# A change to a kernel

A Trainium2 kernel in raw Bass. Each change is traced through the code before it is run; then its result is given, and at the end why.

## The inputs

From the reference program:

~~~python
D_MODEL = 1024
BATCH = 1
SEQ = 512
DEPTH = 2
GRID_W = 64
CTX_LEN = 256
NORM_EPS = 1e-6
ROPE_BASE = 10000.0
N_MOD = 6
MLA_HEADS = 8
MLA_Q_LORA = 384
MLA_KV_LORA = 256
MLA_NOPE = 64
MLA_ROPE = 32
MLA_V = 64
MLA_WIDTH = MLA_HEADS * MLA_V
MLA_SCALE = (MLA_NOPE + MLA_ROPE) ** -0.5
ATTN_Q_BLOCK = 128
POOL_WINDOWS = (2, 4, 8, 16)
POOL_GROUPS = 4
POOL_GROUP_DIM = 128
POOL_WIDTH = POOL_GROUPS * POOL_GROUP_DIM
SWA_Q_HEADS = 8
SWA_KV_HEADS = 2
SWA_HEAD_DIM = 64
SWA_WINDOW = 128
SWA_BLOCK = 128
SWA_WIDTH = SWA_Q_HEADS * SWA_HEAD_DIM
SWA_SCALE = SWA_HEAD_DIM ** -0.5
N_BRANCHES = 3
IN_SPLITS = (MLA_Q_LORA, MLA_KV_LORA, MLA_ROPE, POOL_WIDTH, SWA_Q_HEADS * SWA_HEAD_DIM, SWA_KV_HEADS * SWA_HEAD_DIM, SWA_KV_HEADS * SWA_HEAD_DIM, N_BRANCHES * D_MODEL)
IN_OFFSETS = tuple(sum(IN_SPLITS[:j]) for j in range(len(IN_SPLITS) + 1))
IN_WIDTH = IN_OFFSETS[-1]
N_EXPERTS = 64
TOP_K = 8
N_GROUPS = 8
TOPK_GROUPS = 4
D_EXPERT = 256
D_SHARED = 256
~~~

The reference program's inputs, by name, type and shape:

~~~text
x: float32 [1, 512, 1024]
c: float32 [1, 1024]
ctx: float32 [1, 256, 1024]
c_ctx: float32 [1024]
w_mod: float32 [2, 1024, 6144]
b_mod: float32 [2, 6144]
g_mix: float32 [2, 1024]
g_ffn: float32 [2, 1024]
w_in: float32 [2, 1024, 5024]
g_mla_q: float32 [2, 384]
g_mla_kv: float32 [2, 256]
w_mla_uq: float32 [2, 384, 768]
w_mla_ukv: float32 [2, 256, 1024]
w_pool: float32 [2, 4, 128, 128]
pool_scale: float32 [2, 512]
swa_sink: float32 [2, 8]
w_br_mla: float32 [2, 512, 1024]
w_br_pool: float32 [2, 512, 1024]
w_br_swa: float32 [2, 512, 1024]
w_out: float32 [2, 1024, 1024]
w_router: float32 [2, 1024, 64]
router_bias: float32 [2, 64]
w_exp_gate: float32 [2, 64, 1024, 256]
w_exp_up: float32 [2, 64, 1024, 256]
w_exp_down: float32 [2, 64, 256, 1024]
w_sh_gate: float32 [2, 1024, 256]
w_sh_up: float32 [2, 1024, 256]
w_sh_down: float32 [2, 256, 1024]
g_final: float32 [1024]
~~~

## The kernel

This version passes the check below. Parts that the changes do not touch are left out, as marked.

~~~python
from contextlib import ExitStack
import concourse.bass as bass
from concourse import mybir
F32, F32R, BF16, I32 = mybir.dt.float32, mybir.dt.float32r, mybir.dt.bfloat16, mybir.dt.int32
ALU, ACT, AX = mybir.AluOpType, mybir.ActivationFunctionType, mybir.AxisListType
P = 128
D, DEPTH, SEQ, CTX = 1024, 2, 512, 256
DK = D // P
TOK = CTX + SEQ
NT, CT = TOK // P, CTX // P
EPS = 1e-6
QL, KVL, ROPE, POOLW, SWQ, SWKV = 384, 256, 32, 512, 512, 128
OFF_CQ, OFF_CKV, OFF_U, OFF_QS, OFF_KS, OFF_G = 0, 384, 672, 1184, 1696, 1952
HEADS, NOPE, VD, HD = 8, 64, 64, 64
MLA_SCALE, SWA_SCALE = (NOPE + ROPE) ** -0.5, HD ** -0.5
PIECES = 20
HALF = [2 + 2 * k for k in range(DK)]
GATE_PANELS = 3 * (D // 256)
E, DE, TOPK, GROUPS, KEEP = 64, 256, 8, 8, 4
# ... lines 20 to 25 left out
UNROLL = 4
# ... lines 27 to 29 left out
RING, SLOT = 3, 4096
NVEC = 73
V_B, V_GM, V_GF, V_PS, V_GQ, V_GKV = 0, 48, 56, 64, 68, 71
CONSTS = {}
# ... lines 34 to 39 left out
MASK, MASK2 = 640, 512
def active(l):
    return list(range(NT)) if l < DEPTH - 1 else list(range(CT, NT))
def max_blocks(l):
    return (len(active(l)) * P * TOPK + E * (P - 1)) // P
# ... lines 45 to 62 stand in the diff
            if not panels or all(q[0] != p for q in panels):
                panels.append([p, job])
            for q in panels:
                if q[0] == p:
                    q[1] = job
    def modulation(l, p, *between):
# ... lines 69 to 75 stand in the diff
            modulation(*rest.pop(0), *between)
        else:
            for kind, args, kw in between:
# ... lines 79 to 101 stand in the diff
        add("vec", l, drain="dve")
    for p in range(4):
        modulation(0, p)
    for l in range(DEPTH):
        A = active(l)
        for k in range(DK):
            add("h", l, k, drain=alt[k % 2])
        for c in range(2):
            add("ckv", l, c, drain="act", panel=("ckv", l))
        add("kr", l, drain="act", panel=("ckv", l))
        more_modulation(("rk", (l,), dict(drain="dve")))
        add("krp", l, drain="dve")
        for c in range(3):
            add("cq", l, c, drain="act", panel=("cq", l))
        more_modulation(("rq", (l,), dict(drain="dve")))
        for j in range(4):
            add("kn", l, j, drain=alt[j % 2], panel=("ukv", l))
        for t in range(NT):
            add("v", l, t, drain=alt[t % 2], panel=("ukv", l))
        more_modulation()
        for j in range(2):
            add("qr", l, j, drain="act", panel=("uq", l))
            add("qrp", l, j, drain="dve")
        for j in range(4):
            add("qn", l, j, drain=alt[j % 2], panel=("uq", l))
        attention(l, "m")
        add("ks", l, drain="act", panel=("ks", l))
        add("vs", l, drain="act", panel=("ks", l))
        add("ksp", l, drain="dve")
        for c in range(4):
            add("qs", l, c, drain="act", panel=[("qs", l), ("qs_high", l)])
            if c:
                add("qsp", l, c - 1, drain="dve")
        add("u", l, 0, drain="act", panel=("u", l))
        add("qsp", l, 3, drain="dve")
        for c in range(1, 4):
            add("u", l, c, drain="act", panel=("u", l))
        attention(l, "s")
        for g in range(4):
            add("pm", l, g, drain="dve", panel=("pm", l))
        for b in range(3):
            for n2 in range(DK // 2):
                jobs4 = [(k, (l, n2, b, c), dict(drain=e, panel=("merge", l, n2, b)))
# ... lines 145 to 155 left out
        for i, t in enumerate(A):
            add("o", l, t, drain="dve", panel=[("wo", l, 0), ("wo", l, 1)])
# ... lines 158 to 160 left out
        for t in A:
            add("r", l, t, drain="act", panel=("router", l))
        for i, t in enumerate(A):
            add("sg", l, t, drain="dve", panel=("shgu", l))
# ... lines 165 to 170 left out
                add("tab", l, drain="dve")
            for u in A[i - 1:i] + (A[-1:] if i == len(A) - 1 else []):
                add("sT", l, u, drain="act")
                add("sd", l, u, drain="act", panel=("shd", l))
        add("moe", l)
        for s in streams:
            add("bc", l, "gt2", s, drain="act")
        add("tail", l)
    return jobs, names, panels
def build(nc, x, c, ctx, c_ctx, w_mod, b_mod, g_mix, g_ffn, w_in, g_mla_q, g_mla_kv, w_mla_uq, w_mla_ukv, w_pool,
          pool_scale, swa_sink, w_br_mla, w_br_pool, w_br_swa, w_out, w_router, router_bias, w_exp_gate, w_exp_up,
          w_exp_down, w_sh_gate, w_sh_up, w_sh_down, g_final, consts, mask, rope_mla, rope_swa,
          choice, nobody, out):
    H = nc.dram_tensor("h_rows", [TOK + P, HROW], F32, kind="Internal").ap()
    ACC = [nc.dram_tensor(f"acc{i}", [TOK + P, D], F32, kind="Internal").ap() for i in range(2)]
    LISTS = [nc.dram_tensor(f"slot_list{l}", [P * LISTN, 1], I32, kind="Internal").ap() for l in range(DEPTH)]
    XS = nc.dram_tensor("x_saved", [TOK, D], F32, kind="Internal").ap()
    jobs, names, panels = make_plan()
    panel_no = {p[0]: n for n, p in enumerate(panels)}
    with ExitStack() as stack:
        def sb(name, n, dt=F32, rows=P):
            return stack.enter_context(nc.sbuf_tensor(name, [rows, n], dt))
        def sem(name):
            return stack.enter_context(nc.semaphore(name))
        start = {}
        def region(name, n):
# ... lines 197 to 202 left out
        K = region("region_k", 6336)
        VY = region("region_v", 6144)
        C = region("region_c", 4608)
        ring = region("ring", RING * SLOT)
# ... lines 207 to 211 left out
        ident = cst("ident")
# ... lines 213 to 220 left out
        scores = sb("scores", NT * E)
# ... lines 222 to 237 left out
        mx, nb = sb("mx", 4), sb("nb", 32)
        den, rden = sb("den", 16), sb("rden", 16)
# ... lines 240 to 253 left out
        hT = HT[:].rearrange("p (k n) -> p k n", k=DK)
        layer_vecs = [K[:, P * l:P * l + P] for l in range(DEPTH)]
        mask_in = K[:, P * DEPTH:P * DEPTH + MASK + MASK2]
        cqT = C[:, 0:2304].rearrange("p (c n) -> p c n", c=3)
# ... lines 258 to 264 stand in the diff
        kr = XA[0:32, 5376:6144]
        rb = Q[:, 0:1536].rearrange("p (c n) -> p c n", c=2)
        QT = Q[:].rearrange("p (h n) -> p h n", h=HEADS)
        KT = K[:, 0:6144].rearrange("p (h n) -> p h n", h=HEADS)
        V = VY[:, 0:3072].rearrange("p (t n) -> p t n", t=NT)
        Ym = VY[:, 3072:6144].rearrange("p (c n) -> p c n", c=4)
        cs_m = VY[:, 3072:4096].rearrange("p (a n) -> p a n", a=2)
        cs_s = VY[:, 0:1024].rearrange("p (a n) -> p a n", a=2)
        Ys = VY[:, 0:3072].rearrange("p (c n) -> p c n", c=4)
# ... lines 274 to 281 stand in the diff
        VS = K[:, 5568:6336].rearrange("p (t n) -> p t n", t=NT)
        U = K[:, 0:4 * UW].rearrange("p (c n) -> p c n", c=4)
        UT = K[:, 4 * UW:6 * UW].rearrange("p (c n) -> p c n", c=2)
        MG = K[:, 0:6144].rearrange("p (k n) -> p k n", k=DK)
        SG = C[:, 0:1536].rearrange("p (a n) -> p a n", a=2)
        mtmp = C[:, 1536:3072].rearrange("p (a n) -> p a n", a=2)
# ... lines 288 to 304 left out
        WSL = [K, VY, ring[:, 0:6144], ring[:, 6144:12288]]
        wgu = [w[:, 0:4096].rearrange("p (g k n) -> p g k n", g=2, k=DK) for w in WSL]
        WSL_r = [K_r, VY_r, ring_r[:, 0:6144], ring_r[:, 6144:12288]]
        wgu_lo = [w[:, 0:4096].rearrange("p (g k n) -> p g k n", g=2, k=DK) for w in WSL_r]
        wgu_hi = [v.rearrange("p (g k n) -> p g k n", g=2, k=2) for v in (
            HT_r[:, 2176:3200], HT_r[:, 3200:4224], HT_r[:, 4224:5248], Q_r[:, 5120:6144])]
# ... lines 311 to 318 stand in the diff
        s_con, s_vec, s_mask = sem("s_con"), sem("s_vec"), sem("s_mask")
        s_vecs = [sem(f"s_vecs{l}") for l in range(DEPTH)]
        s_panel = [sem(f"s_panel{i}") for i in range(RING)]
        filled = sem("filled")
        drained = {"act": sem("drained_act"), "dve": sem("drained_dve")}
        s_x, s_xs, s_xr = sem("s_x"), sem("s_xs"), sem("s_xr")
        s_csm, s_css = sem("s_csm"), sem("s_css")
        ssq_ready, var_ready, rstd_ready, xn_ready = sem("ssq_ready"), sem("var_ready"), sem("rstd_ready"), sem("xn_ready")
# ... lines 327 to 333 stand in the diff
        piece_high, piece_low = sem("piece_high"), sem("piece_low")
        q_stacked, k_stacked = [sem("q_high"), sem("q_low")], [sem("k_high"), sem("k_low")]
        u_zero, pooled = sem("u_zero"), sem("pooled")
        x_new, f_ready, s_h = sem("x_new"), sem("f_ready"), [sem("s_h0"), sem("s_h1")]
        w_ready, s_w = sem("w_ready"), [sem("s_w0"), sem("s_w1")]
        sh_silu, sh_ready, s_sh = sem("sh_silu"), sem("sh_ready"), [sem("s_sh0"), sem("s_sh1")]
        setup_dve, s_zero, tab_ready = sem("setup_dve"), sem("s_zero"), sem("tab_ready")
        s_turns = sem("s_turns")
        cT_zero = sem("cT_zero")
        s_row, s_hz, s_acc1, sink_neg = sem("s_row"), sem("s_hz"), sem("s_acc1"), sem("sink_neg")
        s_comb, combined, s_out = [sem(f"s_comb{i}") for i in range(NT)], sem("combined"), sem("s_out")
        s_gfin, fin_ready = sem("s_gfin"), sem("fin_ready")
        loops_done, layer_done = sem("loops_done"), sem("layer_done")
        L = [{n: sem(f"{n}_{l}") for n in ("wgu0", "wgu1", "wgu2", "wgu3", "wdn0", "wdn1", "wdn2", "wdn3",
# ... lines 348 to 351 left out
        s_choice, s_empty, placed = sem("s_choice"), sem("s_empty"), sem("placed")
        chain = {e: [sem(f"chain_{e}"), 0] for e in ("act", "dve", "pool")}
        def step(e, eng, ins):
            chain[e][1] += 1
            ins.then_inc(chain[e][0], 1)
            eng.wait_ge(chain[e][0], chain[e][1])
        def after(eng, *name):
            j = names[name]
            eng.wait_ge(drained[j.drain], j.count)
        def full(l, kind):
            return l < DEPTH - 1 or kind in ("ckv", "kr", "ks")
        def pview(ps, everything, rows=P):
# ... lines 364 to 366 left out
        def attn(l, br, i):
            t, h = active(l)[i // HEADS], i % HEADS
            if br == "m":
                return t, h, 0, [(0, 0, 512), (512, 512, 256)] if t >= CT else [(0, 0, CTX)]
            if t < CT:
                return t, h, 512, [(512, 0, CTX)]
# ... lines 373 to 378 stand in the diff
            return (HEADS * NT if l else 0) + i + 1
        def tile_no(l, br, t):
            return (2 * NT if l else 0) + (len(active(l)) if br == "s" else 0) + active(l).index(t)
        def column(l, which, s, k):
# ... lines 383 to 393 left out
        def sink_no(l, t):
            return (NT if l else 0) + active(l).index(t) + 1
        def loaded(eng, key):
# ... lines 397 to 399 left out
            eng.wait_ge(s_panel[n % RING], loads)
# ... lines 401 to 421 left out
        def split_now(kind, a):
            if kind == "S" and a[1] == "m" and 18 <= a[2] < 30:
                return [a[2] - 18]
            if kind in ("qs", "qsp"):
                return {1: [12, 13, 14, 15], 2: [16, 17, 18, 19]}.get(a[1], [])
            return []
# ... lines 428 to 438 left out
        def loop_end(eng):
            eng.drain().then_inc(loops_done, 1)
        @block.sync
        def _(sp):
# ... lines 443 to 454 left out
            sp.dma_start(XT[:, 0:CT, :], ctx[0].rearrange("(t p) d -> p t d", p=P)).then_inc(s_x, 16)
            sp.dma_start(XT[:, CT:NT, :], x[0].rearrange("(t p) d -> p t d", p=P)).then_inc(s_x, 16)
# ... lines 457 to 495 left out
            def load_panel(n):
                key, _ = panels[n]
                if n >= RING:
                    sp.wait_ge(filled, panels[n - RING][1].fill)
                for at, ks, src in panel_parts(key):
                    w = src.shape[2]
                    dst = ring[:, SLOT * (n % RING) + at:SLOT * (n % RING) + at + ks * w]
                    sp.dma_start(dst.rearrange("p (k n) -> p k n", k=ks), src).then_inc(s_panel[n % RING], 16)
# ... lines 504 to 515 left out
            for l in range(DEPTH):
# ... lines 517 to 520 left out
                sp.wait_ge(filled, names["yT", l, "m", NT - 1].fill)
                sp.dma_start(cs_s, rope_swa).then_inc(s_css, 16)
                load_until(("wo", l, 1))
                sp.wait_ge(filled, names["b", l, 3, 2, 1].fill)
                if l == 0:
                    sp.dma_start(XT[:, 0:CT, :], ctx[0].rearrange("(t p) d -> p t d", p=P)).then_inc(s_xr, 16)
                    sp.dma_start(XT[:, CT:NT, :], x[0].rearrange("(t p) d -> p t d", p=P)).then_inc(s_xr, 16)
                else:
                    sp.dma_start(XT[:, CT:NT, :], XS[CTX:TOK, :].rearrange("(t p) d -> p t d", p=P)).then_inc(s_xr, 16)
# ... lines 530 to 534 left out
                sp.wait_ge(filled, names["o", l, A[-1]].fill)
# ... lines 536 to 557 left out
                sp.wait_ge(filled, names["sd", l, A[-1]].fill)
# ... lines 559 to 582 left out
                else:
                    for i, t in enumerate(A):
                        sp.wait_ge(fin_ready, i + 1)
                        sp.dma_start(out[0, (t - CT) * P:(t - CT + 1) * P, :], XT[:, t, :]).then_inc(s_out, 16)
                    sp.wait_ge(s_out, 16 * len(A))
        @block.tensor
        def _(pe):
            mm = nc.tensor.matmul
            def panel(key):
# ... lines 592 to 610 left out
            def weights2(l, what, col, n):
                i0, per = {"ks": (0, 2), "qs": (4, 1), "u": (12, 1)}[what]
                pe.wait_ge(piece_low, PIECES * l + {"ks": 4, "qs": 12, "u": 20}[what])
                out_ = []
                for k in range(DK):
                    _, at, high = split_piece(l, i0 + k // per)
                    c = 256 * (k % 2) * (per - 1) + col
                    out_.append((high[:, c:c + n], ring_r[:, at + c:at + c + n]))
                return out_
            def turn(ps, tiles):
# ... lines 621 to 627 stand in the diff
                n_blocks = pe.value_load(tab[0:1, 2 * TABN:2 * TABN + 1], min_val=1, max_val=max_blocks(l))
                def turn_tokens(s, gathered):
                    pe.wait_ge(sl[f"gat{s}"], gathered)
                    v = xg[s][:, 0:D].rearrange("s (p k) -> s k p", k=DK)
                    turn(m_tr, [(k * P, v[:, k, :]) for k in range(DK)]).then_inc(sl["tr_done"], 1)
# ... lines 633 to 645 left out
                def turn_hidden(s, n):
                    pe.wait_ge(sl["h_ready"], n + 1)
                    hv = hb[:, s, :].rearrange("s (p c) -> s c p", c=2)
                    turn(m_h, [(cc * P, hv[:, cc, :]) for cc in range(2)]).then_inc(sl["hT_done"], 1)
# ... lines 650 to 653 left out
                with pe.Fori(0, max_turns(l) // UNROLL) as m:
                    with pe.If(UNROLL * m < n_blocks):
                        for r in range(UNROLL):
                            n, s, w, before = UNROLL * m + r + 1, (r + 1) % 2, (r + 1) % UNROLL, r
# ... lines 658 to 661 left out
                            with pe.If(n <= n_blocks):
                                pe.wait_ge(sl[f"wdn{before}"], 16 * (m + 1))
# ... lines 664 to 671 left out
                            with pe.If(n < n_blocks):
                                turn_hidden(s, n)
            pe.wait_ge(s_con, 16)
            fills = []
            for job in jobs:
# ... lines 677 to 684 stand in the diff
                    last = turn(ps, [(0, vecs[0:16, :])])
                elif kind == "vec":
                    pe.wait_ge(s_vecs[a[0]], 96)
                    last = turn(ps, [(0, layer_vecs[a[0]][0:NVEC, :])])
                elif kind == "modr":
# ... lines 690 to 709 left out
                elif kind in ("cq", "ckv", "kr"):
                    l = a[0]
                    col, width, key = {"cq": (0, 384, "cq"), "ckv": (0, 288, "ckv"), "kr": (256, 288, "ckv")}[kind]
# ... lines 713 to 750 left out
                elif kind == "S":
                    l, br, i = a
                    t, h, _, parts = attn(l, br, i)
# ... lines 754 to 766 left out
                    for at, key, n in parts:
                        if br == "m":
                            last = mm(ps[:, at:at + n], QT[0:96, h, t * P:t * P + P], KT[0:96, h, key:key + n], start=True, stop=True)
                            continue
                        for low in range(2):
# ... lines 772 to 804 stand in the diff
                    src = QS[a[1] % 2] if kind == "qsp" else KS
                    last = mm(ps[:, 0:SEQ], cst("perm16"), src[:, CTX:TOK], start=True, stop=True)
                elif kind == "vs":
                    w = weights2(a[0], "ks", SWKV, SWKV)
# ... lines 809 to 823 left out
                elif kind in ("g", "b"):
                    l, n2, b, cc = a
                    buf = panel(("merge", l, n2, b))
# ... lines 827 to 897 left out
                elif kind == "pos":
                    l, t = a
                    A = active(l)
                    pe.wait_ge(w_ready, A.index(t) + 1 + (NT if l else 0))
# ... lines 902 to 915 left out
                elif kind == "moe":
                    for before in fills[-3:]:
                        pe.wait_ge(drained[before.drain], before.count)
# ... lines 919 to 921 left out
                if job.drain:
                    last.then_inc(filled, 1)
        @block.scalar
        def _(act):
            A_ = nc.scalar.activation
            def copy(o, i):
                return A_(o, i, ACT.Copy)
            def copy_scaled(o, i, factor):
                return A_(o, i, ACT.Copy, scale=factor)
            def moe(l):
# ... lines 932 to 934 left out
                def tokens(s, count):
                    act.wait_ge(sl["tr_done"], count)
                    copy(xT_hi[s], m_tr.rearrange("p (k s) -> p k s", k=DK)).then_inc(sl["xgT_a"], 1)
                def weights_of(w, turns, before):
                    act.wait_ge(sl[f"wgu{w}"], 32 * turns)
                    for c in range(4):
                        if before is not None:
                            act.wait_ge(sl["gu_part"], 4 * before + c + 1)
                        copy(wgu_hi[c], wgu[w][:, :, 2 * c:2 * c + 2, :]).then_inc(sl["w_hi"], 1)
                def silu(s, count):
                    act.wait_ge(sl["gu_part"], 4 * count)
# ... lines 946 to 952 left out
                with act.Fori(0, max_turns(l) // UNROLL) as m:
                    with act.If(UNROLL * m < n_blocks):
                        for r in range(UNROLL):
# ... lines 956 to 962 left out
                            with act.If(n <= n_blocks):
                                act.wait_ge(sl["dn_done"], n)
                                act.wait_ge(sl[f"scat{1 - s}"], 16 * (UNROLL // 2 * m + r // 2 + 1))
                                copy(yb[:, 1 - s, 0:512], m_y[:, 0:512]).then_inc(sl["y_a"], 1)
            def weights_high(l, i):
                at = loaded(act, gate_key(l, i))
                if i == 0:
                    act.wait_ge(filled, names["yT", l, "s", NT - 1].fill)
                for k0, piece in gate_weights(i):
                    ins = copy(piece, ring[:, at + 256 * k0:at + 256 * k0 + piece.shape[1]])
                if gate_key(l, i)[3]:
                    ins = copy(ring_r[:, at + 3072:at + 4096], ring[:, at + 2048:at + 3072])
                ins.then_inc(w_high, 1)
            for job in jobs:
                kind, a, ps = job.kind, job.args, slot[job.slot] if job.drain else None
                mine = job.drain == "act"
                l = a[0] if a else 0
                last = None
                if kind == "modr" and a == (0, 0):
                    for t in range(NT):
                        act.wait_ge(s_x, 32)
# ... lines 984 to 989 left out
                if mine:
                    act.wait_ge(filled, job.fill)
# ... lines 992 to 1038 left out
                elif kind == "v" and mine:
                    last = copy(V[:, a[1], :], ps[:, 0:512])
                elif kind == "S":
                    _, br, i = a
                    t, h, at, parts = attn(l, br, i)
                    w = sum(n for _, _, n in parts)
# ... lines 1045 to 1050 stand in the diff
                        last = A_(Pb[:, i % 2, 0:w], ps[:, 0:w], ACT.Exp, scale=-1.0, bias=nb[:, 8 * (g % 2) + h:8 * (g % 2) + h + 1],
                                  accum_out=den[:, 8 * (g % 2) + h:8 * (g % 2) + h + 1])
                    else:
                        A_(Pb[:, i % 2, 0:w], Pb[:, i % 2, 0:w], ACT.Exp, scale=-1.0, bias=nb[:, 8 * (g % 2) + h:8 * (g % 2) + h + 1],
                           accum_out=den[:, 8 * (g % 2) + h:8 * (g % 2) + h + 1]).then_inc(exp_ready, 1)
                        if h == HEADS - 1:
                            act.wait_ge(sink_sum, sink_no(l, t))
# ... lines 1058 to 1068 stand in the diff
                    last = A_(sview(QS[a[1] % 2], full(l, kind)), pview(ps, full(l, kind)), ACT.Copy, scale=-SWA_SCALE)
                elif kind == "ks":
                    last = copy(sview(KS, True), pview(ps, True))
                elif kind == "qsp":
                    act.wait_ge(roped, 8 * l + 5 + a[1])
                    for h in (2 * a[1], 2 * a[1] + 1):
                        r, _ = halves(h)
                        copy(sview(QQ[r:r + 64, h, :], full(l, "qs")), sview(QS[a[1] % 2][r:r + 64, :], full(l, "qs")))\
                            .then_inc(q_stacked[0], 1)
                    if a[1] == 3:
                        act.wait_ge(filled, panels[panel_no["stack", l] - RING][1].fill)
                        for kv in range(2):
                            for r in (64 * kv, 64 - 64 * kv):
                                copy(keys2(l)[r:r + 64, 0, kv, :], KS[64 * kv:64 * kv + 64, :]).then_inc(k_stacked[0], 1)
# ... lines 1083 to 1090 left out
                elif kind == "g":
                    i = gate_no(*a[1:])
                    if i >= 2:
                        after(act, "b", l, *gate_args(i - 2))
                    ev = full(l, kind)
# ... lines 1096 to 1101 stand in the diff
                    if a[3] == 0 and i + 1 < GATE_PANELS:
                        weights_high(l, i + 1)
                elif kind == "bc":
                    last = copy(BC[a[1], a[2]], ps)
# ... lines 1106 to 1115 left out
                elif kind == "sg":
                    n = active(l).index(a[1])
                    act.wait_ge(filled, job.fill)
# ... lines 1119 to 1151 left out
                if last is not None:
                    last.then_inc(drained["act"], 1)
                if kind == "S" and a[1] == "m" and a[2] in HALF:
                    k = HALF.index(a[2])
                    copy(h_hi[:, k, :], hT[:, k, :]).then_inc(h_high, 1)
                for i in split_now(kind, a) if kind != "qsp" else ():
                    key, at, high = split_piece(l, i)
                    loaded(act, key)
                    if i == 4:
                        act.wait_ge(filled, panels[panel_no["qs_high", l] - RING][1].fill)
                    elif i == 12:
                        act.wait_ge(filled, names["yT", l, "m", NT - 1].fill)
                    copy(high, ring[:, at:at + 512]).then_inc(piece_high, 1)
        @block.vector
        def _(dve):
            vec = nc.vector
            tt, ts, stt = vec.tensor_tensor, vec.tensor_scalar, vec.scalar_tensor_tensor
            def link(ins):
                step("dve", dve, ins)
# ... lines 1171 to 1189 left out
            def route(l, t):
# ... lines 1191 to 1224 left out
                ts(Wt[:, n % 2, :], t3, inv, ROUTED, ALU.mult, ALU.mult).then_inc(w_ready, 1)
            def place_tokens(l, t, ps):
                M, (base, u, b) = Mb[:, t * E:t * E + E], (key[:, i * E:i * E + E] for i in range(3))
                n = active(l).index(t)
                a, _ = CONSTS["thr"]
# ... lines 1230 to 1234 left out
                vec.tensor_reduce(b, past, AX.X, ALU.add).then_inc(drained["dve"], 1)
                dve.wait_ge(drained["dve"], names["pos", l, t].count)
# ... lines 1237 to 1242 left out
            def moe(l):
# ... lines 1244 to 1270 left out
                with dve.Fori(0, max_turns(l) // UNROLL) as m:
                    with dve.If(UNROLL * m < n_blocks):
                        for r in range(UNROLL):
# ... lines 1274 to 1280 left out
                            with dve.If(n <= n_blocks):
                                dve.wait_ge(sl["dn_done"], n)
                                dve.wait_ge(sl[f"scat{1 - s}"], 16 * (UNROLL // 2 * m + r // 2 + 1))
                                vec.tensor_copy(yb[:, 1 - s, 512:1024], m_y[:, 512:1024]).then_inc(sl["y_b"], 1)
                            with dve.If(n < n_blocks):
                                turned_hidden(s, n)
            def combine(l):
# ... lines 1288 to 1302 left out
                for i, t in enumerate(A):
# ... lines 1304 to 1306 left out
                    tt(XT[:, t, :], XT[:, t, :], a[:, 0, :], ALU.add).then_inc(combined, 1)
# ... lines 1308 to 1310 left out
            vec.memset(cT[:], 0.0).then_inc(cT_zero, 1)
# ... lines 1312 to 1314 left out
            vec.memset(zero[:], 0.0).then_inc(s_zero, 1)
            for job in jobs:
                kind, a, ps = job.kind, job.args, slot[job.slot] if job.drain else None
                mine = job.drain == "dve"
                l = a[0] if a else 0
                last = None
                if kind == "mod" and a == (0, 0):
# ... lines 1322 to 1324 left out
                    for t in range(NT):
                        ts(XN[:, t, :], XT[:, t, :], rstd[:, t:t + 1], None, ALU.mult).then_inc(xn_ready, 1)
# ... lines 1327 to 1334 left out
                if mine:
                    dve.wait_ge(filled, job.fill)
# ... lines 1337 to 1342 left out
                elif kind == "mod":
# ... lines 1344 to 1349 left out
                    if a[1] in (3, 11):
                        last.then_inc(drained["dve"], 1)
                        last = None
                        dve.wait_ge(drained["dve"], job.count)
# ... lines 1354 to 1366 left out
                elif kind in ("rq", "rk"):
# ... lines 1368 to 1370 left out
                    ts(v, pview(ps, ev), 1.0 / (KVL if i else QL), EPS, ALU.mult, ALU.add).then_inc(drained["dve"], 1)
                    dve.wait_ge(drained["dve"], job.count)
                    vec.reciprocal(v, v).then_inc(rms_rec, 1)
                    dve.wait_ge(rms_sqrt, 2 * l + 2 - i)
                    n, buf, g0 = (2, ckvT, V_GKV) if i else (3, cqT, V_GQ)
# ... lines 1376 to 1386 left out
                elif kind in ("qsp", "ksp"):
                    if kind == "ksp":
                        dve.wait_ge(s_css, 16 * (l + 1))
                    rotate(QS[a[1] % 2] if kind == "qsp" else KS, ps, cs_s, "s").then_inc(roped, 1)
                    dve.wait_ge(roped, 8 * l + (5 + a[1] if kind == "qsp" else 4))
                    if kind == "qsp":
                        dve.sem_inc(drained["dve"], 1)
# ... lines 1394 to 1412 left out
                elif kind == "S":
                    _, br, i = a
                    t, h, at, parts = attn(l, br, i)
                    w = sum(n for _, _, n in parts)
                    g = tile_no(l, br, t)
                    dve.wait_ge(filled, job.fill)
                    b1 = nb[:, 8 * (g % 2) + h:8 * (g % 2) + h + 1]
# ... lines 1420 to 1425 stand in the diff
                            band = masks[:, MASK:MASK + MASK2]
                        else:
                            band = masks[:, MASK - w:MASK]
                        ns = sink[:, (2 * l + 1) * HEADS + h:(2 * l + 1) * HEADS + h + 1]
                        vec.tensor_tensor_reduce(Pb[:, i % 2, 0:w], ps[:, at:at + w], band, 1.0, ns, ALU.add, ALU.min,
                                                 b1).then_inc(drained["dve"], 1)
                        if h == HEADS - 1:
                            dve.wait_ge(drained["dve"], job.count)
# ... lines 1434 to 1453 stand in the diff
                    last = ts(Yp[:, g, CTX:TOK], ps[:, 0:SEQ], sc, None, ALU.mult)
                    if l < DEPTH - 1:
                        last = ts(Yp[:, g, 0:CTX], ps[:, 512:512 + CTX], sc, None, ALU.mult)
                elif kind == "b":
                    _, n2, b, cc = a
# ... lines 1459 to 1469 left out
                    if cc == 0 and i + 1 < GATE_PANELS:
                        last.then_inc(drained["dve"], 1)
                        last = None
                        weights_low(l, i + 1)
                elif kind == "o":
# ... lines 1475 to 1484 left out
                    tt(XT[:, t, :], XT[:, t, :], otmp, ALU.add).then_inc(drained["dve"], 1)
# ... lines 1486 to 1493 left out
                    tt(fr, fr, BC["B2", s], ALU.add).then_inc(f_ready, 1)
# ... lines 1495 to 1514 left out
                elif kind == "tab":
# ... lines 1516 to 1521 left out
                    last.then_inc(drained["dve"], 1)
                    last = None
                    dve.wait_ge(drained["dve"], job.count)
# ... lines 1525 to 1527 left out
                    loop_end(dve)
                elif kind == "tail":
                    combine(l)
                if last is not None:
# ... lines 1532 to 1542 stand in the diff
        @block.gpsimd
        def _(pool):
            gp = nc.gpsimd
            turns = s_turns
            def link(ins):
                step("pool", pool, ins)
            for l in range(DEPTH):
                pool.dma_start(bias[:, l * E:l * E + E], router_bias[l].partition_broadcast(P)).then_inc(s_row, 16)
                pool.dma_start(sink[:, 2 * l * HEADS:(2 * l + 1) * HEADS], swa_sink[l].partition_broadcast(P)).then_inc(s_row, 16)
# ... lines 1552 to 1563 left out
            for l in range(DEPTH):
                A, sl = active(l), L[l]
                pool.wait_ge(filled, names["yT", l, "m", NT - 1].fill)
# ... lines 1567 to 1621 left out
                def add_block(s, k, before):
                    at = column(k)
                    pool.wait_ge(sl[f"scat{s}"], 16 * (before + 1))
# ... lines 1625 to 1635 left out
                pool.wait_ge(filled, names["sd", l, A[-1]].fill)
# ... lines 1637 to 1706 left out
def kernel(**inputs):
# ... lines 1708 to 1711 left out
    arrays, args = {}, []
    for name, a in [(n, inputs[n]) for n in _INS] + list(constants().items()):
        a = np.ascontiguousarray(a)
        arrays[f"in_{name}"] = a
        args.append(nc.dram_tensor(f"in_{name}", a.shape, mybir.dt.from_np(a.dtype), kind="ExternalInput").ap())
    args.append(nc.dram_tensor("out_0", (1, SEQ, D), F32, kind="ExternalOutput").ap())
# ... lines 1718 to 1720 left out
~~~

## The check

Each version is built for the chip and then run in the instruction-level simulator with its race detector on. The run must end, and the outputs must be finite and agree with the reference within bounds. A version can fail by a data race, a semaphore race, a deadlock, NaN or inf, wrong values, a read of memory that it has not written, or a refusal by the build. The simulator fills memory that was never written with NaN and refuses most reads of bytes that still belong to an earlier tile. The race detector takes semaphore waits and drains, with what follows from them, as order. Queue order serves between TensorE's matmuls and transposes, except in the row-tile case below; on another engine it does not order a compute instruction's write after an earlier compute instruction's read, whatever the distance. It also counts as data races, when nothing orders them, two engines on one PSUM bank and 32-partition quadrant, reads included; two matmuls from different row tiles of one tiling mode into one bank and quadrant; and two Pool instructions in which different Q7 cores both read or both write the same 16 partitions, the cores being counted from each operand's start partition. A wait on an engine's compute instruction covers its earlier compute instructions. Most reads of SBUF or PSUM bytes last written under another tensor's name are refused, padding included.

## Change 1, to the kernel above

~~~diff
--- before.py
+++ after.py
@@ -45,18 +45,34 @@
 def max_turns(l):
     return -(-max_blocks(l) // UNROLL) * UNROLL
 class Job:
-    def __init__(self, kind, args, drain, slot, fill, count):
+    def __init__(self, kind, args, drain, slot, fill, count, before):
         self.kind, self.args, self.drain, self.slot, self.fill, self.count = kind, args, drain, slot, fill, count
+        self.before = before
+BANKS = {"slot0": (0, 2), "slot1": (2, 2), "slot2": (4, 2), "T0": (4, 1), "T1": (5, 1), "T2": (6, 1), "O": (7, 1)}
+SHARED = {"slot2": ("T0", "T1"), "T0": ("slot2",), "T1": ("slot2",)}
+def turned_units(n):
+    return [list(range(n))] if n <= 3 else [[0, 1, 2], list(range(3, n))]
+def key_count(l, br, t):
+    if br == "m":
+        return NT if t >= CT else CT
+    return CT if t < CT else min(NT - 1, t + 1) - max(CT, t - 1) + 1 + CT
 def make_plan():
     jobs, names, panels = [], {}, []
     counts = {"act": 0, "dve": 0}
-    def add(kind, *args, drain=None, panel=None):
+    used = {"slot": 0, "T": 0}
+    last = {}
+    def add(kind, *args, drain=None, panel=None, buf=None):
         if drain is None:
-            jobs.append(Job(kind, args, None, None, None, None))
+            jobs.append(Job(kind, args, None, None, None, None, None))
             return
         counts[drain] += 1
-        n = counts["act"] + counts["dve"]
-        job = Job(kind, args, drain, (n - 1) % 3, n, counts[drain])
+        if buf in (None, "T"):
+            ring = buf or "slot"
+            buf = f"{ring}{used[ring] % 3}"
+            used[ring] += 1
+        before = [last.pop(b) for b in (buf,) + SHARED.get(buf, ()) if b in last]
+        job = Job(kind, args, drain, buf, counts["act"] + counts["dve"], counts[drain], before)
+        last[buf] = job
         jobs.append(job)
         names[(kind,) + args] = job
         for p in (panel if isinstance(panel, list) else [panel] if panel else []):
@@ -69,7 +85,7 @@
         add("modr", l, p, drain="act", panel=("mod", l, p))
         for kind, args, kw in between:
             add(kind, *args, **kw)
-        add("mod", l, p, drain="dve")
+        add("mod", l, p, drain="dve", panel=("mod", l, p))
     rest = [(0, p) for p in range(4, 12)] + [(l, p) for l in range(1, DEPTH) for p in range(12)]
     def more_modulation(*between):
         if rest:
@@ -79,23 +95,33 @@
                 add(kind, *args, **kw)
     def attention(l, br):
         items = [(t, h) for t in active(l) for h in range(HEADS)]
+        stacked = [("stack", l)] if br == "s" else None
+        def scores(i):
+            if i < len(items):
+                add("S", l, br, i, drain="act" if br == "m" else "dve", panel=stacked, buf=f"slot{i % 2}")
+        scores(0)
+        scores(1)
         late = []
-        stacked = [("stack", l)] if br == "s" else None
-        add("S", l, br, 0, drain="act" if br == "m" else "dve", panel=stacked)
-        for i in range(len(items) + 2):
-            if l == 0 and i in {"m": (3, 8, 13, 17), "s": (16,)}[br]:
-                more_modulation()
-            if i + 1 < len(items):
-                add("S", l, br, i + 1, drain="act" if br == "m" else "dve", panel=stacked)
-            if i < len(items):
-                add("T", l, br, i, drain="act" if i % 2 else "dve")
+        for p in range(len(items) // 2 + 2):
+            modulated = rest.pop(0) if l == 0 and p in {"m": (2, 4, 6, 8), "s": (8,)}[br] and rest else None
+            if modulated:
+                add("modr", *modulated, drain="act", panel=("mod",) + modulated, buf="T")
+            for i in (2 * p, 2 * p + 1):
+                scores(i + 2)
+            for i in (2 * p, 2 * p + 1):
+                if i < len(items):
+                    for u in range(len(turned_units(key_count(l, br, items[i][0])))):
+                        add("T", l, br, i, u, drain="dve" if i % 2 else "act", buf="T")
             for t in late:
-                add("yT", l, br, t, drain="act")
+                add("yT", l, br, t, drain="dve", buf="T")
             late = []
-            if 1 <= i <= len(items):
-                add("PV", l, br, i - 1)
-                if items[i - 1][1] == HEADS - 1:
-                    late.append(items[i - 1][0])
+            if modulated:
+                add("mod", *modulated, drain="dve", panel=("mod",) + modulated, buf="T")
+            if 1 <= p <= len(items) // 2:
+                add("PV", l, br, 2 * p - 2, drain="dve", buf="O")
+                if items[2 * p - 1][1] == HEADS - 1:
+                    late.append(items[2 * p - 1][0])
+        used["slot"] = 0
     alt = ["act", "dve"]
     add("cvec", drain="act")
     for l in range(DEPTH):
@@ -258,7 +284,8 @@
         ckvT = C[:, 2304:3840].rearrange("p (c n) -> p c n", c=2)
         tmp_rope = {"m": C[:, 3840:4352], "s": C[:, 0:512]}
         def modrow(l, p):
-            return VY[:, 4096:4608] if (l, p) < (0, 7) else C[:, 4096:4608]
+            at = SLOT * (panel_no["mod", l, p] % RING)
+            return ring[:, at:at + 512]
         XN = Q[:].rearrange("p (t d) -> p t d", t=NT)
         sq = XA[:, 0:3840].rearrange("p (c n) -> p c n", c=5)
         qr = XA[:, 3840:5376].rearrange("p (c n) -> p c n", c=2)
@@ -274,8 +301,7 @@
         Yp = Q[:, 0:3072].rearrange("p (c n) -> p c n", c=4)
         Y = {"m": Ym, "s": Ys}
         Pb = C[:, 0:1536].rearrange("p (a n) -> p a n", a=2)
-        PTb = C[:, 1536:3072].rearrange("p (a n) -> p a n", a=2)
-        ytok = C[:, 3072:4096].rearrange("p (a n) -> p a n", a=2)
+        PTb = C[:, 1536:4608].rearrange("p (a n) -> p a n", a=4)
         QS = [C[:, 2560 + 768 * i:3328 + 768 * i] for i in range(2)]
         QQ = Q_r.rearrange("p (h n) -> p h n", h=HEADS)
         KS = K[:, 4800:5568]
@@ -311,8 +337,7 @@
         wdn = [w[:, 4096:6144].rearrange("p (c n) -> p c n", c=2) for w in WSL]
         comb = [w[:, 2048 * i:2048 * i + 2048].rearrange("p (a n) -> p a n", a=2) for w in WSL[0:2] for i in range(3)]
         PS = stack.enter_context(nc.psum_tensor("ps", [P, 4096], F32))
-        slot = [PS[:, 1024 * i:1024 * i + 1024] for i in range(3)]
-        OB = [PS[:, 3072:3584], PS[:, 3584:4096]]
+        slot = {name: PS[:, 512 * at:512 * (at + n)] for name, (at, n) in BANKS.items()}
         m_gu = [PS[:, 0:512], PS[:, 512:1024]]
         m_tr, m_y = PS[:, 1024:2048], PS[:, 2048:3072]
         m_h = PS[:, 3072:3328]
@@ -327,7 +352,7 @@
         pre_ssq, pre_var, pre_rstd, summed = sem("pre_ssq"), sem("pre_var"), sem("pre_rstd"), sem("summed")
         rms_rec, rms_sqrt, cn_ready = sem("rms_rec"), sem("rms_sqrt"), sem("cn_ready")
         roped, rope_copied = sem("roped"), sem("rope_copied")
-        max_ready, exp_ready, o_full, o_drained = sem("max_ready"), sem("exp_ready"), sem("o_full"), sem("o_drained")
+        max_ready, exp_ready, rden_ready = sem("max_ready"), sem("exp_ready"), sem("rden_ready")
         sink_sum, sink_exp = sem("sink_sum"), sem("sink_exp")
         h_high, h_low, w_high, w_low = sem("h_high"), sem("h_low"), sem("w_high"), sem("w_low")
         y_high, y_low = sem("y_high"), sem("y_low")
@@ -373,6 +398,13 @@
             a, b = max(CT, t - 1), min(NT - 1, t + 1)
             n = (b - a + 1) * P
             return t, h, 512 - n, [(512 - n, a * P, n), (512, 0, CTX)]
+        def units(l, br, i):
+            return turned_units(len(key_tiles(l, br, i)))
+        def turned(eng, l, br, i):
+            for u in range(len(units(l, br, i))):
+                after(eng, "T", l, br, i, u)
+        def turning_done(eng, l, br, i):
+            eng.wait_ge(filled, names["T", l, br, i, len(units(l, br, i)) - 1].fill)
         def key_tiles(l, br, i):
             return [k // P + j for _, k, n in attn(l, br, i)[3] for j in range(n // P)]
         def exp_no(l, i):
@@ -621,7 +653,6 @@
                 for at, t in tiles:
                     last = nc.tensor.transpose(ps[0:t.shape[1], at:at + t.shape[0]], t, ident[0:t.shape[0], 0:t.shape[0]])
                 return last
-            tiles_done = [0]
             def moe(l):
                 sl = L[l]
                 pe.wait_ge(tab_ready, l + 1)
@@ -677,8 +708,8 @@
                 kind, a = job.kind, job.args
                 if job.drain:
                     ps = slot[job.slot]
-                    if len(fills) >= 3:
-                        pe.wait_ge(drained[fills[-3].drain], fills[-3].count)
+                    for before in job.before:
+                        pe.wait_ge(drained[before.drain], before.count)
                     fills.append(job)
                 if kind == "cvec":
                     pe.wait_ge(s_vec, 32)
@@ -772,33 +803,31 @@
                             last = mm(ps[:, at:at + n], QQ[:, h, t * P:t * P + P], keys2(l)[:, low, h // 4, key:key + n],
                                       start=low == 0, stop=low == 1)
                 elif kind == "T":
-                    l, br, i = a
+                    l, br, i, u = a
                     if br == "m":
                         after(pe, "S", l, br, i)
                     else:
                         pe.wait_ge(exp_ready, exp_no(l, i))
-                    n = len(key_tiles(l, br, i))
-                    last = turn(ps, [(j * P, Pb[:, i % 2, j * P:j * P + P]) for j in range(n)])
+                    last = turn(ps, [(at * P, Pb[:, i % 2, j * P:j * P + P]) for at, j in enumerate(units(l, br, i)[u])])
                 elif kind == "PV":
                     l, br, i = a
                     t, h = attn(l, br, i)[:2]
-                    g = tiles_done[0]
-                    after(pe, "T", l, br, i)
-                    if h == 0 and g >= 2:
-                        pe.wait_ge(o_drained, g - 1)
+                    turned(pe, l, br, i)
+                    turned(pe, l, br, i + 1)
                     ks = key_tiles(l, br, i)
                     for j, kt in enumerate(ks):
-                        v = V[:, kt, VD * h:VD * h + VD] if br == "m" else VS[:, kt, HD * (h // 4):HD * (h // 4) + HD]
-                        last = mm(OB[g % 2][:, VD * h:VD * h + VD], PTb[:, i % 2, j * P:j * P + P], v,
-                                  start=j == 0, stop=j == len(ks) - 1)
-                    if h == HEADS - 1:
-                        last.then_inc(o_full, 1)
-                        tiles_done[0] += 1
+                        for hh in range(2):
+                            v = V[:, kt, VD * (h + hh):VD * (h + hh) + VD] if br == "m" else VS[:, kt, HD * (h // 4):HD * (h // 4) + HD]
+                            last = mm(ps[VD * hh:VD * hh + VD, 0:P], v, PTb[:, (i + hh) % 4, j * P:j * P + P],
+                                      start=j == 0, stop=j == len(ks) - 1)
                 elif kind == "yT":
                     l, br, t = a
                     g = tile_no(l, br, t)
-                    pe.wait_ge(o_drained, g + 1)
-                    last = turn(ps, [(j * P, ytok[:, g % 2, j * P:j * P + P]) for j in range(4)])
+                    pe.wait_ge(rden_ready, g + 1)
+                    for h in range(HEADS):
+                        at, col = VD * (h % 2), 8 * (g % 2) + h
+                        last = mm(ps[at:at + VD, h // 2 * P:h // 2 * P + P], rden[:, col:col + 1].broadcast_to([P, VD]), ident,
+                                  start=True, stop=True)
                 elif kind in ("qsp", "ksp"):
                     l = a[0]
                     after(pe, kind[:2], *a)
@@ -1045,6 +1074,8 @@
                     g = tile_no(l, br, t)
                     if br == "m":
                         act.wait_ge(max_ready, max_no(l, i))
+                        if i >= 2:
+                            turning_done(act, l, br, i - 2)
                     else:
                         after(act, "S", l, br, i)
                     if br == "m":
@@ -1058,11 +1089,8 @@
                             A_(nb[:, 16 + 8 * (g % 2):24 + 8 * (g % 2)], nb[:, 16 + 8 * (g % 2):24 + 8 * (g % 2)], ACT.Exp)\
                                 .then_inc(sink_exp, 1)
                 elif kind == "T" and mine:
-                    n = P * len(key_tiles(l, a[1], a[2]))
-                    last = copy(PTb[:, a[2] % 2, 0:n], ps[:, 0:n])
-                elif kind == "yT":
-                    t = a[2]
-                    last = copy(Y[a[1]][:, :, t * P:t * P + P], ps[:, 0:512].rearrange("p (c n) -> p c n", c=4))
+                    js = units(*a[0:3])[a[3]]
+                    last = copy(PTb[:, a[2] % 4, P * js[0]:P * js[-1] + P], ps[:, 0:P * len(js)])
                 elif kind == "qs":
                     if a[1] >= 2:
                         act.wait_ge(q_stacked[1], 8 * l + 2 * a[1] - 2)
@@ -1096,6 +1124,8 @@
                     A_(sview(SG[:, i % 2, :], ev), pview(ps, ev), ACT.Sigmoid).then_inc(drained["act"], 1)
                     if a[1] == a[3] == 0 and a[2]:
                         t0 = 0 if full(l, kind) else CTX
+                        if a[2] == 2:
+                            after(act, "yT", l, "s", NT - 1)
                         for k in range(4):
                             copy(y_hi[a[2]][:, k, t0:TOK], (Ym, Yp, Ys)[a[2]][:, k, t0:TOK]).then_inc(y_high, 1)
                     i = gate_panel(*a[:3])
@@ -1420,6 +1450,8 @@
                     if br == "m":
                         vec.tensor_reduce(b1, ps[:, 0:w], AX.X, ALU.min).then_inc(max_ready, 1)
                     else:
+                        if i >= 2:
+                            turning_done(dve, l, br, i - 2)
                         if t < CT:
                             band = masks[:, MASK - CTX:MASK]
                         elif t == NT - 1:
@@ -1434,20 +1466,24 @@
                             tt(nb[:, 16 + 8 * (g % 2):24 + 8 * (g % 2)], nb[:, 8 * (g % 2):8 * (g % 2) + 8],
                                sink[:, 2 * l * HEADS:(2 * l + 1) * HEADS], ALU.add).then_inc(sink_sum, 1)
                 elif kind == "T" and mine:
-                    n = P * len(key_tiles(l, a[1], a[2]))
-                    last = vec.tensor_copy(PTb[:, a[2] % 2, 0:n], ps[:, 0:n])
-                elif kind == "PV" and a[2] % HEADS == HEADS - 1:
+                    js = units(*a[0:3])[a[3]]
+                    last = vec.tensor_copy(PTb[:, a[2] % 4, P * js[0]:P * js[-1] + P], ps[:, 0:P * len(js)])
+                elif kind == "PV":
                     _, br, i = a
-                    t = attn(l, br, i)[0]
-                    g = tile_no(l, br, t)
-                    dve.wait_ge(o_full, g + 1)
-                    d8, r8 = den[:, 8 * (g % 2):8 * (g % 2) + 8], rden[:, 8 * (g % 2):8 * (g % 2) + 8]
-                    if br == "s":
-                        dve.wait_ge(sink_exp, sink_no(l, t))
-                        link(tt(d8, d8, nb[:, 16 + 8 * (g % 2):24 + 8 * (g % 2)], ALU.add))
-                    link(vec.reciprocal(r8, d8))
-                    tt(ytok[:, g % 2, :].rearrange("p (h n) -> p h n", h=HEADS), OB[g % 2].rearrange("p (h n) -> p h n", h=HEADS),
-                       r8.unsqueeze(2).broadcast_to([P, HEADS, VD]), ALU.mult).then_inc(o_drained, 1)
+                    t, h = attn(l, br, i)[:2]
+                    vec.tensor_copy(Y[br][:, h // 2, t * P:t * P + P], ps[:, 0:P]).then_inc(drained["dve"], 1)
+                    if h == HEADS - 2:
+                        g = tile_no(l, br, t)
+                        d8, r8 = den[:, 8 * (g % 2):8 * (g % 2) + 8], rden[:, 8 * (g % 2):8 * (g % 2) + 8]
+                        if br == "s":
+                            dve.wait_ge(sink_exp, sink_no(l, t))
+                            link(tt(d8, d8, nb[:, 16 + 8 * (g % 2):24 + 8 * (g % 2)], ALU.add))
+                        vec.reciprocal(r8, d8).then_inc(rden_ready, 1)
+                elif kind == "yT":
+                    _, br, t = a
+                    after(dve, "PV", l, br, HEADS * active(l).index(t) + HEADS - 2)
+                    y = Y[br][:, :, t * P:t * P + P]
+                    last = tt(y, y, ps[:, 0:512].rearrange("p (c n) -> p c n", c=4), ALU.mult)
                 elif kind == "pm":
                     g = a[1]
                     sc = vecT[:, l * NVEC + V_PS + g:l * NVEC + V_PS + g + 1]
@@ -1532,11 +1568,11 @@
                     last.then_inc(drained["dve"], 1)
                 elif kind in ("krp", "qrp", "ksp"):
                     dve.sem_inc(drained["dve"], 1)
-                if kind == "T" and a[1] == "m" and a[2] in HALF:
+                if kind == "T" and a[1] == "m" and a[2] in HALF and a[3] == 0:
                     k = HALF.index(a[2])
                     dve.wait_ge(h_high, DK * l + k + 1)
                     tt(h_lo[:, k, :], hT[:, k, :], h_hi[:, k, :], ALU.subtract).then_inc(h_low, 1)
-                for i in split_now("S" if kind == "T" else kind, a) if kind in ("T", "qsp") else ():
+                for i in split_now("S" if kind == "T" else kind, a) if kind == "qsp" or kind == "T" and a[3] == 0 else ():
                     _, at, high = split_piece(l, i)
                     dve.wait_ge(piece_high, PIECES * l + i + 1)
                     tt(ring_r[:, at:at + 512], ring[:, at:at + 512], high, ALU.subtract).then_inc(piece_low, 1)
~~~

### Trace

1. The diff, hunk by hunk.
- `Job` gains `before`. `BANKS` maps slot0-2 to banks 0-1, 2-3 and 4-5, T0/T1/T2 to banks 4/5/6, and O to bank 7. `make_plan` has its own counters and a `last` table.
- `mod` now also holds its panel.
- `attention` works on pairs: S in slot i%2, T split into units over the T ring, yT in T (dve), PV in O (dve).
- `modrow` moves into its own ring slot. `PTb` grows to four buffers at C[1536:4608], and `ytok` goes.
- `slot` becomes a dictionary, `OB` goes, `rden_ready` replaces `o_full`/`o_drained`, and `units`, `turned`, `turning_done` appear.
- PE: waits come from `job.before`; T per unit, PV into two partition halves, yT as a broadcast of `rden`.
- ACT: `turning_done` before the S write into `Pb`; T per unit; a yT wait before the `y_hi` copy.
- DVE: `turning_done` in the s branch; T per unit; PV copy, reciprocal, yT multiply; splits only at unit 0.

2. Do shared banks get a wait? `before = [last.pop(b) for b in (buf,) + SHARED.get(buf, ()) if b in last]`. If slot2 was last, T0 pops it and T1 then finds no slot2 entry. PE has already waited for slot2's drain when it filled T0, and its waits are sequential, so T1 is covered. In the other direction slot2 pops both T0 and T1. This closes.

3. `modrow`: ACT writes the first 512 columns of the slot whose panel modr has just read. ACT waits on `filled` for modr, so the matmuls are done. The slot is refilled only at `panels[n - RING][1].fill`, which is now mod's fill because `mod` carries `panel=("mod", l, p)`. This closes at that argument.

4. PV: lhsT is V [128 keys, 64] and rhs is `PTb` [128 keys, 128 queries]. The outputs go to partitions 0:64 and 64:128 of bank 7. Do the interleaved `start` flags clear each other? The Trainium skill's PSUM page gives the zero region as the bank times the quadrants written, so quadrants 0-1 and 2-3 are independent. These are column tiles of one row tile. The result lands as `Y[br][:, h // 2, ...]`, even head low and odd head high, the layout the transposed `ytok` had. This closes.

5. yT: out[m, n] = sum over k of rden[k]·ident[k, n] = rden[n], repeated on 64 partitions, for eight heads over columns 0:512 of one bank. `pe.wait_ge(rden_ready, g + 1)` guards the read. Are the denominators of h=6 and h=7 complete at the reciprocal? DVE waited for PV's fill, PE waited for the T drains of both heads, and those T's waited on the exps. The multiply follows `after(dve, "PV", ...)` of the last pair, so Y holds its copy. This closes.

6. Reuse of `rden`, tile g+2: DVE has by then waited for the fill of yT g. `den` in tile g+2 is written by ACT after a DVE semaphore (max or S drain) later than the reciprocal of tile g. This closes.

7. `Pb[:, i % 2]` is rewritten by S(i) while T(i-2) may still be reading it. The new order issues S(i) on PE before T(i-2), so an explicit wait is needed: `if i >= 2: turning_done(act, l, br, i - 2)`, that is `eng.wait_ge(filled, names["T", l, br, i, len(units(l, br, i)) - 1].fill)`. The race is closed. Can the wait always be met? The queues have to be walked.

8. Plan order for pair p: optional modr, S(2p+2), S(2p+3), the T units of 2p, the T units of 2p+1, yT, mod, PV(2p-2). ACT walks its jobs in this order. T of an even item drains on ACT, T of an odd item on DVE (`drain="dve" if i % 2 else "act"`).

9. First trips, layer 0, br "m", items 0-15 (t = 0, 1): `key_count` gives CT = 2, one unit each.
- p=0: ACT at S(2) waits for T(0) filled. PE runs S(2), then S(3) after S(1) has drained, then T(0) in T0. No T buffer has a pending drain behind ACT's wait.
- ACT at S(3) waits for T(1), in T1. Its `before` is at most a much earlier job on slot2. PE issues it and ACT goes on to drain T(0).
- p=2 with a modr: modr, T(4) and T(5) take three different buffers. modr drains on ACT before S(6). Earlier yT, mod and odd T jobs drain on DVE, ahead of DVE's S jobs of this pair. These trips run.

10. Middle trip, p=8: items 16 and 17 have t = 2 ≥ CT, so there are NT = 6 key tiles. `attn` returns (0,0,512) and (512,512,256), 4+2 = 6, and `turned_units(6)` gives [0,1,2] and [3,4,5]. Jobs: modr (T buffer y-1), S(18), S(19), T(16,u0) in y, T(16,u1) in y+1, T(17,u0) in y+2 = y-1, T(17,u1) in y+3 = y mod 3.
- `last[y]` is T(16,u0), so T(17,u1).before holds T(16,u0), drained by ACT.

11. Can PE fill T(17,u1)? It runs `pe.wait_ge(drained["act"], T(16,u0).count)`. ACT reaches T(16,u0) only after S(18) and S(19).
- ACT at S(18) waits for T(16,u1) filled. Buffers y and y+1 hold older jobs already drained ahead of this point, so PE fills them and ACT passes.
- ACT at S(19) runs `turning_done(act, 0, "m", 17)`, which is a wait for `filled` ≥ T(17,u1).fill. PE increments `filled` once per job, in order, so only T(17,u1) itself brings it there.
- T(17,u1) waits for ACT's drain of T(16,u0), which stands behind S(19) in ACT's queue.
- Could `drained["act"]` reach that count otherwise? T(16,u0).count exceeds S(19).count, and each ACT job adds one in turn, so no.
The cycle is ACT S(19) → PE T(17,u1) → ACT T(16,u0) → ACT S(19).

12. Does timing help? The waits are static counts in fixed queues. Four units over three buffers have to be filled before ACT passes its wait at S(19), on every schedule. The modr in this pair does not change it, since only units four apart matter.

13. Branch s: the same shape sits on DVE with `turning_done(dve, l, br, i - 2)`. DVE at S(2p+3) waits for T(2p+1) filled, whose last unit may need T(2p,u0), drained by ACT. ACT's s-branch S(2p+3) waits for DVE's S(2p+3). That closes another cycle wherever both items have two units, such as t = 3 with 5 key tiles. It comes later.

14. Splits: `qs_high` waits for the panel three before it, the mod of p=8, whose fill precedes S(22). That alone would be met. DVE's `a[3] == 0` keeps each split to one. `y_hi[2]` gains its wait on the DVE-written Ys. Nothing fails earlier here. The body of modr/mod and other region aliases are left out and do not bear on the cycle.

15. Weighing: the data paths of PV, yT and `modrow` trace as correct. The first fault, certain on every schedule, is the circular wait in layer 0, branch m, pair p=8. A second of the same kind stands in branch s. The forecast is a deadlock.

Verdict before the run: it deadlocks (chance of passing: 3 in 100).

### Result

The version deadlocked.

~~~text
DeadlockException: Deadlock detected!
simulate(): machine quiescent with 21 timeline(s) still parked — deadlock:
  core 0 I-10818: parked on SemWait { wait: SyncWait { sync_type: semaphore, id: 108, ant_name: Some("filled"), wait_mode: sem_ge_imm, wait_value: Some(107), wait_reg: None }, receive_overhead_ns: 8 }
  core 0 I-121: parked on SemWait { wait: SyncWait { sync_type: semaphore, id: 108, ant_name: Some("filled"), wait_mode: sem_ge_imm, wait_value: Some(218), wait_reg: None }, receive_overhead_ns: 0 }
  core 0 I-13015: parked on SemWait { wait: SyncWait { sync_type: semaphore, id: 108, ant_name: Some("filled"), wait_mode: sem_ge_imm, wait_value: Some(107), wait_reg: None }, receive_overhead_ns: 7 }
[cut]
~~~

## Trying a fix

Steps 10 and 11 found this fault. Recounted over the plan, `T(17,u1)` is fill 107, the value in both printed 107 waits: ACT at `S(19)` and, likely, DVE at that unit. `S(19)` precedes `T(16,u0)`, whose buffer the unit needs. Step 13's cycle shares this order.

~~~diff
--- before.py
+++ after.py
@@ -109,5 +109,4 @@
             for i in (2 * p, 2 * p + 1):
                 scores(i + 2)
-            for i in (2 * p, 2 * p + 1):
                 if i < len(items):
                     for u in range(len(turned_units(key_count(l, br, items[i][0])))):
~~~

The plan becomes S(2p+2), units of T(2p), S(2p+3), units of T(2p+1). Before either engine waits for T(2p+1), ACT can drain T(2p), in both branches; `turning_done` stays and still guards `Pb`. Counts and fills are derived from the plan, so they follow. PTb's four buffers remain ordered by PV before T. The remaining risk is a region overlap or order in left-out lines that the deadlock hid. Chance of passing: 77 in 100.

The patched version passed the check.

The run confirms the reordered plan in the simulator; it was not run on a chip. The patch cures the fault: `turning_done` keeps its guard and the T ring its three buffers. PE no longer issues S(2p+3) ahead of T(2p)'s units. The same line serves both branches, and no run tested branch s alone. The DVE attribution stays a guess, since the message names no engine. The feared conflict in left-out lines did not appear.

## Why change 1 failed

A wait on another engine may stand in a fixed queue only if nothing it needs stands behind it in that same queue. The rule comes from the code: queue order and the static counts in `job.before`. Before the change PE filled S(i+2) after T(i), so the `filled` wait already protected `Pb`, and no `turning_done` stood ahead of a T drain. The Trainium skill's page on debugging hangs lists unsatisfiable semaphore waits as a cause, so a chip would hang too.

The trace in hindsight. The forecast of a deadlock was right, and steps 10 and 11 decided it. Step 12 is wrong in one detail: the units that matter are three places apart in the T ring, the first and the fourth, not four apart. Step 3 rested on the modr and mod bodies, which are left out. The patched version does not touch those lines, so its pass settles in the simulator the doubts about `modrow`, the PV column tiles, the yT broadcast and `rden` reuse. The second cycle, in step 13 for branch s, was never reached by the failing run. The patched version does not have it: ACT can drain T(2p,u0) before it or DVE comes to S(2p+3). For the t = 3 items, 3 + 2 = 5 key tiles is correct.

To carry over. When a change splits one job into several units over a small buffer ring and adds waits on a job's last unit, walk each engine's queue for a pair with the most units, and check that the drain freeing the reused buffer does not depend, directly or through another engine, on anything that stands behind that wait in its queue.
